# A change to a kernel

A Trainium2 kernel in Tile. Each change is traced through the code before it is run; then its result is given, and at the end why.

## The inputs

From the reference program:

~~~python
D_MODEL = 1024
BATCH = 1
SEQ = 1024
DEPTH = 1
GRID_W = 64
CTX_LEN = 256
N_MIXERS = 3
N_MOD = 6
NORM_EPS = 1e-6
FFN_HIDDEN = ((8 * D_MODEL + 3 * 256 - 1) // (3 * 256)) * 256
S5_GROUP_CH = 16
S5_GROUPS = D_MODEL // S5_GROUP_CH
S5_STATE = 64
SSD_D_INNER = 2 * D_MODEL
SSD_HEADDIM = 64
SSD_HEADS = SSD_D_INNER // SSD_HEADDIM
SSD_GROUPS = 8
SSD_HPG = SSD_HEADS // SSD_GROUPS
SSD_STATE = 128
SSD_CONV = 5
SSD_CHUNK = 128
SSD_BC_DIM = 2 * 2 * SSD_GROUPS * SSD_STATE
SSD_CONV_DIM = SSD_D_INNER + SSD_BC_DIM
SSD_IN_DIM = SSD_D_INNER + SSD_CONV_DIM + 2 * SSD_HEADS
NA_HEADS = 16
NA_HEAD_DIM = D_MODEL // NA_HEADS
NA_ROWS = 8
NA_COLS = 16
N_S5 = (DEPTH + N_MIXERS - 1) // N_MIXERS
N_SSD = (DEPTH + N_MIXERS - 2) // N_MIXERS
N_NA = (DEPTH + N_MIXERS - 3) // N_MIXERS
kernel_name = "hybrid_s5_ssd_natten_prefix_dit"
F32 = jnp.float32
~~~

The reference program's inputs, by name, type and shape:

~~~text
x: float32 [1, 1024, 1024]
c: float32 [1, 1024]
ctx: float32 [1, 256, 1024]
c_ctx: float32 [1024]
ada_w: float32 [1, 1024, 6144]
ada_b: float32 [1, 6144]
norm_mix: float32 [1, 1024]
norm_ffn: float32 [1, 1024]
norm_final: float32 [1024]
ffn_w1: float32 [1, 1024, 2816]
ffn_w3: float32 [1, 1024, 2816]
ffn_w2: float32 [1, 2816, 1024]
s5_lam_re: float32 [1, 2, 64, 64]
s5_lam_im: float32 [1, 2, 64, 64]
s5_log_step: float32 [1, 2, 64]
s5_b_re: float32 [1, 2, 64, 64, 16]
s5_b_im: float32 [1, 2, 64, 64, 16]
s5_c_re: float32 [1, 2, 64, 16, 64]
s5_c_im: float32 [1, 2, 64, 16, 64]
s5_d: float32 [1, 1024]
s5_w_glu: float32 [1, 1024, 1024]
s5_b_glu: float32 [1, 1024]
ssd_w_in: float32 [0, 1024, 8256]
ssd_conv_w: float32 [0, 5, 6144]
ssd_conv_b: float32 [0, 6144]
ssd_dt_bias: float32 [0, 2, 32]
ssd_a_log: float32 [0, 2, 32]
ssd_d: float32 [0, 32]
ssd_norm: float32 [0, 2048]
ssd_w_out: float32 [0, 2048, 1024]
na_w_qkv: float32 [0, 1024, 3072]
na_w_o: float32 [0, 1024, 1024]
na_rpb: float32 [0, 16, 15, 31]
~~~

## The kernel

This version passes the check below. Parts that the changes do not touch are left out, as marked.

~~~python
import math
from contextlib import ExitStack
from itertools import chain
import numpy as np
import concourse.bass as bass
import concourse.tile as tile
from concourse import mybir
F32 = mybir.dt.float32
R32 = mybir.dt.float32r
I32 = mybir.dt.int32
AF = mybir.ActivationFunctionType
OP = mybir.AluOpType
AX = mybir.AxisListType
P = 128
D = 1024
SEQ = 1024
CTX = 256
FH = 2816
NFT = FH // P
T = 8
G = 64
HC = 16
NS = 64
EPS = 1e-6
MAGIC = 12582912.0
HOWS = "PPPP PPEE PEEE EEEE"
ZEN = "VVSVSVSV"
# ... lines 28 to 36 left out
def s5_ffn_kernel(tc, a, out):
    nc = tc.nc
    V, S, E, PE, SY = nc.vector, nc.scalar, nc.gpsimd, nc.tensor, nc.sync
    ctx = ExitStack()
    with ctx:
        ctx.enter_context(tc.manual_schedule())
        sb = ctx.enter_context(tc.tile_pool(name="sb", bufs=1))
        def region(tag, kb, dt=F32):
            return sb.tile([P, int(kb * 256)], dt, tag=tag, name=tag)
        def view(reg, kb, shape, parts=P):
            off = int(round(kb * 256))
            n = int(np.prod(shape))
            v = reg[:parts, off:off + n]
            if len(shape) > 1:
                names = "abcdef"[:len(shape)]
                v = v.rearrange(f"p ({' '.join(names)}) -> p {' '.join(names)}",
                                **{k: d for k, d in zip(names, shape)})
            return v
        ENG = {"S": S, "V": V, "E": E}
        R0 = region("r0", 7)
        RA = region("ra", 80.5)
        RU = region("ru", 40)
        RC = [region(f"c{i}", 16) for i in range(4)]
        RXa, RXc = region("rxa", 8), region("rxc", 8)
        RW = region("rw", 6)
        def bc(ap, axis, n):
            sh = list(ap.shape)
            sh.insert(axis, n)
            return ap.unsqueeze(axis).to_broadcast(sh)
        def tt(o, x, y, op, eng=V):
            eng.tensor_tensor(out=o, in0=x, in1=y, op=op)
        def stt(o, x, s, y, op0, op1, eng=V):
            eng.scalar_tensor_tensor(out=o, in0=x, scalar=s, in1=y, op0=op0, op1=op1)
        def ts(o, x, s1, op0, s2=None, op1=None, eng=V):
            if op1 is None:
                eng.tensor_scalar(out=o, in0=x, scalar1=s1, scalar2=None, op0=op0)
            else:
                eng.tensor_scalar(out=o, in0=x, scalar1=s1, scalar2=s2, op0=op0, op1=op1)
        MUL, ADD, SUB = OP.mult, OP.add, OP.subtract
        pos = [0.0]
        def small(shape, parts=P):
            v = view(R0, pos[0], shape, parts)
            pos[0] += int(np.prod(shape)) / 256
            assert pos[0] <= 7, pos[0]
            return v
# ... lines 82 to 91 left out
        LS = small([2, 3, G])
        KD = small([2, 4, 2, HC])[:, 0]
# ... lines 94 to 98 left out
        STB = 20.125
        STQ = [view(RA, STB * q + 0.125, [160, 2, 16]) for q in range(4)]
        STE = view(RA, 0, [4, 161, 2, 16]).rearrange("p q c r e -> p c q r e")[:, 1:]
        U = view(RU, 0, [G, 160])
        Y = view(RU, 0, [8, T, P])
        CL = [view(r, 0, [2, 2, 8, T, HC]) for r in RC]
        dr = ctx.enter_context(tc.tile_pool(name="dram", bufs=1, space=bass.MemoryType.DRAM))
        psA = tc.tile_pool(name="psA", bufs=1, space=bass.MemoryType.PSUM, reuse_waits="tile")
        pA = psA.__enter__()
        def pool(name):
            p_ = tc.tile_pool(name=name, bufs=1, space=bass.MemoryType.PSUM, reuse_waits="tile")
            return p_, p_.__enter__()
        prow = pA.tile([P, 512], F32, tag="r3", name="prow")
        LTa = pA.tile([P, 512], F32, tag="r0", name="lta")
        LTb = pA.tile([P, 512], F32, tag="r1", name="ltb")
        lbt = pA.tile([P, 512], F32, tag="r4", name="lbt")
        V.memset(prow, 0.0)
        psW, pW = pool("psW")
        NW = [4]
        def pw(shape=(4, P)):
            return pW.tile([P] + list(shape), F32, tag="w", name="pw", bufs=NW[0])
        def pv2():
            return pW.tile([P, 2, 512], F32, tag="v", name="pv", bufs=2)
# ... lines 122 to 132 left out
        BXY = view(RC[0], 0, [2, 2, 2, 16, HC])
# ... lines 134 to 138 left out
        def ada1_load(h):
            for k in range(8):
                SY.dma_start(stage[h][k], adaw[k * P:(k + 1) * P, 0:2048].rearrange("p (b n) -> p b n", b=2)[:, :, 512 * h:512 * h + 512])
# ... lines 142 to 144 left out
        def ps_(i):
            return (LTa, lbt)[i // 8][:, G * (i % 8):G * (i % 8) + G]
        def t_(i):
            return view(RA, 0.75 + 0.25 * i, [G])
# ... lines 149 to 155 left out
        def ada1(h, *ks):
            for k in ks:
                for b in range(2):
                    i = 2 * b + h
                    PE.matmul(prow[32 * i:32 * i + 2], scs[:, k], stage[h][k][:, b], start=k == 0, stop=k == 7, tile_position=(0, 32 * i))
# ... lines 161 to 193 left out
        SC = [(-1) ** j / math.factorial(2 * j + 1) for j in range(7)]
        CC = [(-1) ** j / math.factorial(2 * j) for j in range(8)]
# ... lines 196 to 225 left out
        PWF = view(RXa, 0, [T, 2, 2, 32])
        PW = view(RA, 76.5, [8, 2, G])
        CP = view(RA, 5.5, [T, 2, G])
# ... lines 229 to 231 left out
        LQ = [t.rearrange("p (r e) -> p r e", e=G) for t in (LTa[:, 0:192], LTa[:, 192:384])]
# ... lines 233 to 245 left out
        def cmul(o, x, tmps=(LTa, view(RXc, 0, [256]))):
            m = x.shape[1]
            a_, b_ = (t[:, :128 * m].rearrange("p (m r n) -> p m r n", m=m, r=2) for t in tmps)
            yr, yi = (bc(bc(yb[:, i], 1, 2), 1, m) for i in range(2))
            tt(a_, x, yr, MUL)
            tt(b_, x[:, :, ::-1], yi, MUL)
            tt(o[:, :, 0], a_[:, :, 0], b_[:, :, 0], SUB)
            tt(o[:, :, 1], a_[:, :, 1], b_[:, :, 1], ADD)
        def dup(pt, src):
            for d in range(2):
                sl = slice(64 * d, 64 * d + 64)
                for j in range(2):
                    PE.matmul(pt[64 * j:64 * j + 64, :, sl], ident[:, sl], src(d), start=True, stop=True)
# ... lines 259 to 270 left out
        S.activation(rsb, rsb, AF.Sqrt, bias=epsc[:, 0:1], scale=1.0 / D)
        LB = view(RC[2], 8, [2, T, P])
        def lb_dup(d, i, pt):
            pt = pt.rearrange("p (s g) -> p s g", s=T)
            PE.matmul(pt, cid[:, d], CP[:, :, i] if d else CP[:, ::-1, i], start=True, stop=True)
            S.activation(LB[:, i, :, G * d:G * d + G], pt, AF.Copy, scale=sgn[:, 0:1] if i else 1.0)
# ... lines 277 to 279 left out
        ada1(0, *range(3, 8))
        psW.__exit__(None, None, None)
        psW, pW = pool("psV")
        def pw_mul(o, x, y):
            m = x.shape[1]
            a_, b_ = (view(RA, kb, [m, 2, G]) for kb in (42, 43))
            yr, yi = (bc(bc(y[:, i], 1, 2), 1, m) for i in range(2))
            tt(a_, x, yr, MUL, E)
            tt(b_, x[:, :, ::-1], yi, MUL, E)
            tt(o[:, :, 0], a_[:, :, 0], b_[:, :, 0], SUB, E)
            tt(o[:, :, 1], a_[:, :, 1], b_[:, :, 1], ADD, E)
        LH = view(RXc, 0, [2, 3, G])
        SQ = [LS[:, 0], view(RXa, 7.25, [3, G]), LH[:, 0], LH[:, 1], LS[:, 1]]
        def power8():
            pt = pv2()[:, 0, 0:128].rearrange("p (r q d e) -> p r q d e", r=2, q=8, d=2)
            for gp in range(2):
                for d in range(2):
                    sl = slice(64 * d, 64 * d + 64)
                    PE.matmul(pt[64 * gp:64 * gp + 64, :, :, d], ident[:, sl],
                              PW[:, 7].rearrange("p r (q e t) -> p r q e t", q=8, t=2)[:, :, :, :, gp], start=True, stop=True)
            pt = pt.rearrange("p r q d e -> p r (q d e)")
            S.copy(SQ[0][:, 0::2], pt)
            S.activation(SQ[0][:, 1], pt[:, 1], AF.Copy, scale=-1.0)
            S.copy(LQ[0], SQ[0])
# ... lines 304 to 316 left out
        def pw_full(n):
            pt = pv2()[:, 0].rearrange("p (t i d a) -> p t i d a", t=4, i=2, d=2)
            for gp in range(2):
                for d in range(2):
                    PE.matmul(pt[64 * gp:64 * gp + 64, :, :, d], ident[:, 64 * d:64 * d + 64], PW[:, 4 * n:4 * n + 4, :, gp::2],
                              start=True, stop=True)
            S.copy(PWF[:, 4 * n:4 * n + 4], pt)
        PMUL = (1, 3, 5, 6, 8, 10, 13)
        def bd(hb):
            return divmod((0, 2, 1, 3)[hb] if hb < 4 else hb, 2)
# ... lines 327 to 329 left out
        BB = view(RC[3], 8, [2, G, HC])
        def bls(hb):
            return BL1[hb % 5], BL2[hb % 3]
        def bl_make(hb, o2=None):
            if hb >= 16:
                return
            b, d = bd(hb)
            es = slice(64 * d + 8 * b, 64 * d + 8 * b + 8)
            for i in range(2):
                l_ = bc((LBP[hb][:, i] if hb in LBP else LB[:, i, :, es]).rearrange("p s g -> p g s"), 3, HC)
                tt(o2 if i and o2 is not None else bls(hb)[i], bc(BXY[:, b // 2 % 2, i, d, 8 * (b % 2):8 * (b % 2) + 8], 2, T), l_, MUL, E if hb in PMUL else V)
        LBP = {}
        def lb_psum(hb, eng=V):
            n, o = {0: (0, 0), 2: (0, 128), 4: (1, 384), 7: (0, 0), 9: (0, 128), 11: (1, 384), 12: (2, 384), 14: (0, 0),
                    15: (0, 128)}[hb]
            bank = (lbt, LTa, tq)[n]
            b, d = bd(hb)
            LBP[hb] = bank[:, o:o + 128].rearrange("p (i s g) -> p i s g", i=2, s=T)
            src = LB[:, :, :, 64 * d + 8 * b:64 * d + 8 * b + 8]
            if eng is S:
                S.copy(LBP[hb], src)
            else:
                eng.tensor_copy(LBP[hb], src)
        def bl_sum(hb):
            if 4 <= hb < 16:
                E.dma_start(bls(hb)[0], bls(hb)[1], accum_op=ADD)
            elif hb < 4:
                tt(bls(hb)[0], bls(hb)[0], bls(hb)[1], ADD, E)
        def bl_tr(hb, copy=True):
            b, d = bd(hb)
            t1 = bls(hb)[0]
            pt, w_ = pv2(), Win[hb % 3]
            for j in range(2):
                for i in range(4):
                    PE.transpose(pt[:, j, P * i:P * i + P], t1[:, 4 * j + i].rearrange("p s h -> p (s h)"), ident)
            if not copy:
                return pt, w_
            S.copy(w_.rearrange("p j i n -> p (j i n)"), pt.rearrange("p j n -> p (j n)"))
            bb_copy(hb)
        def bb_copy(hb):
            b, d = bd(hb)
            S.copy(BB[:, d, 8 * b:8 * b + 8], bls(hb)[0][:, :, 7 if d == 0 else 0])
        r4, mx = view(RA, 74, [4, P]), view(RA, 76, [2, 2, 32])
        def mix_rows():
            S.copy(r4, prow.rearrange("p (m n) -> p m n", m=4))
        def mix_turn():
            for m in range(4):
                PE.transpose(prow[:, P * m:P * m + P], r4[:, m], ident)
        def mix_scale(h):
            hs, pt = slice(4 * h, 4 * h + 4), prow.rearrange("p (m n) -> p m n", m=4)
            for r in range(2):
                tt(cb[:, r, :, hs], pt.rearrange("p m (b j q) -> p b j m q", b=2, j=2)[:, :, h, :, r], modb[:, 0:2, hs], ADD)
            stt(cb[:, :, 1, hs], cb[:, :, 1, hs], 1.0, bc(nrm[:, 0, hs], 1, 2), ADD, MUL)
            for r in range(2):
                tt(mx[:, r].rearrange("p b (j g) -> p b j g", g=T), bc(cb[:, r, :, hs], 3, T), bc(bc(msk, 1, 4), 1, 2), MUL)
        pcol = prow[:, 0:128].rearrange("p (r b g) -> p r b g", r=2, b=2)
        def mix_sel(h):
            PE.matmul(colp[:, :, 32 * h:32 * h + 32], sel, mx[:, 0], start=True, stop=True)
            PE.matmul(pcol, sel, mx, start=True, stop=True)
        def mix_cols(h, eng=V):
            o = cols[:, :, :, 32 * h:32 * h + 32]
            if eng is S:
                S.copy(o, pcol)
            else:
                eng.tensor_copy(o, pcol)
        def u_ctx(b):
            gs = slice(8 * b, 8 * b + 8)
            tt(Xc[:, gs], Xc[:, gs], bc(cols[:, 1, 1, gs], 2, 32), MUL, E)
            tt(Xc[:, gs], Xc[:, gs], bc(cols[:, 1, 0, gs], 2, 32), ADD, E)
        def rs_lat(b):
            if b < 8:
                gs = slice(8 * b, 8 * b + 8)
                tt(X[:, gs], X[:, gs], bc(rsp, 1, 8), MUL)
        def u_act(b, n0, n1):
            for g in range(8 * b + n0, 8 * b + n1):
                S.activation(X[:, g], X[:, g], AF.Identity, bias=cols[:, 0, 0, g:g + 1], scale=cols[:, 0, 1, g:g + 1])
        def u_lat(b, n0=0):
            gs = slice(8 * b + n0, 8 * b + 8)
            tt(X[:, gs], X[:, gs], bc(colp[:, 1, gs], 2, P), MUL)
            tt(X[:, gs], X[:, gs], bc(colp[:, 0, gs], 2, P), ADD)
# ... lines 410 to 413 left out
        stg = (stg + sl_ + (sx_ + stg[:4] + sl_) * 2 + (sx_ + stg[:4]) * 3)[:64]
        was = [max([j for j in range(i) if stg[j] is stg[i]], default=-1) for i in range(64)]
        ada_at = [0, 0]
        abr = view(RW, 4, [512], 8)
        SY.dma_start(abr, a["abr"])
        def ada_load(m):
            while ada_at[0] < min(64, m):
                i = ada_at[0]
                h, k, b = i // 32, i // 4 % 8, i % 4
                c0 = (2 + b) * D + 512 * h
                SY.dma_start(stg[i], adaw[k * P:(k + 1) * P, c0:c0 + 512])
                ada_at[0] += 1
        def ada(n):
            if ada_at[1] == 0:
                for b in range(4):
                    PE.matmul(pm[32 * b:32 * b + 2], ident[0:8, 2 * b:2 * b + 2], abr, start=True, stop=False, tile_position=(0, 32 * b))
            for i in range(ada_at[1], n):
                while ada_at[0] < 64 and was[ada_at[0]] < i:
                    ada_load(ada_at[0] + 1)
                h, k, b = i // 32, i // 4 % 8, i % 4
                PE.matmul(pm[32 * b:32 * b + 2], sc3[:, k, 1 - h:3 - h], stg[i], start=False, stop=i >= 60, tile_position=(0, 32 * b))
                ada_at[1] += 1
        tq = None
        V.reciprocal(rsp, rsx)
        rs_lat(0)
# ... lines 439 to 493 left out
        def rot_ops(dst, src, lq, e0, eng, tmps):
            n, ne = dst.shape[1], dst.shape[3]
            ta, tb = (t[:, :2 * n * ne].rearrange("p (s r e) -> p s r e", r=2, e=ne) for t in tmps)
            return [lambda: tt(ta, src, bc(bc(lq[:, 0, e0:e0 + ne], 1, 2), 1, n), MUL, eng),
                    lambda: tt(tb, src[:, :, ::-1], bc(lq[:, 1:3, e0:e0 + ne], 1, n), MUL, eng),
                    lambda: tt(dst, dst, ta, ADD, eng),
                    lambda: tt(dst, dst, tb, ADD, eng)]
        def rot(*args):
            for op in rot_ops(*args):
                op()
        def rots(*args):
            for a_ in args:
                rot(*a_, V, (LTb, lbt[:, 256:512]))
        ptmp = [view(RXc, 2 + i, [256]) for i in range(2)]
        def pair(hb, eng):
            b, d = bd(hb)
            e = 8 * (b % 2) + 4 * d
            st = STQ[b // 2][:, :, :, e:e + 4]
            a_ = (st[:, 33:96:2], st[:, 32:95:2], LQ[0] if eng is V else LS[:, 0], 16 * (b // 2) + e)
            if eng is V:
                rots(a_)
            else:
                rot(*a_, E, ptmp)
        def ctx_tree(q, ps, e0=0, e1=16, eng=V):
            st = STQ[q]
            for p in ps:
                w = 2 << p
                lq = SQ[p] if eng is E else LQ[p]
                a_ = (st[:, w - 1:32:w, :, e0:e1], st[:, w // 2 - 1:32:w, :, e0:e1], lq, 16 * q + e0)
                if eng is V:
                    rots(a_)
                else:
                    rot(*a_, E, ptmp)
        def products(ta, tb, src, lq):
            lq = lq.rearrange("p r (q e) -> p q r e", q=4)
            tt(ta, src, bc(lq[:, :, 0], 2, 2), MUL)
            tt(tb, src[:, :, ::-1], lq[:, :, 1:3], MUL)
        def ctx_last():
            ta, tb = (t[:, :128].rearrange("p (q r e) -> p q r e", r=2, q=4) for t in (LTb, tq))
            products(ta, tb, STE[:, 15], LQ[4])
            tt(STE[:, 31], STE[:, 31], ta, ADD)
            tt(STE[:, 31], STE[:, 31], tb, ADD)
        Cs = [view(RXc, kb, [2, 2, 2, 8, HC]) for kb in (4, 0)]
        def cs_load(q, eng=SY):
            eng.dma_start(Cs[q % 2], a["cxy"][:, q])
        def cs_sign(q):
            f = view(RXc, 4 - 4 * (q % 2), [1024])[:, 256:]
            S.activation(f, f, AF.Copy, scale=-1.0)
        MB = view(RXa, 0, [D])
        def cl_ops(q, part, ct, how):
            ri, d = divmod(part, 2)
            def prod(i, o, h=slice(0, 8), eng=E):
                tt(o, bc(Cs[q % 2][:, i, ri, d, h], 2, T),
                   bc(PWF[:, ::1 - 2 * d, i, d, 8 * q + h.start:8 * q + h.stop].rearrange("p t a -> p a t"), 3, HC), MUL, eng)
            def add():
                if how is PE:
                    for h in range(2):
                        hs, pc = slice(4 * h, 4 * h + 4), pw([512])
                        for i, src in enumerate((o, ct)):
                            PE.matmul(pc, ident, src[:, hs].rearrange("p g t h -> p (g t h)"), start=i == 0, stop=i == 1)
                        S.copy(o[:, hs].rearrange("p g t h -> p (g t h)"), pc)
                elif how is SY:
                    E.dma_start(o, ct, accum_op=ADD)
                else:
                    tt(o, o, ct, ADD, E)
            o = CL[q][:, ri, d]
            return [lambda: prod(0, o), lambda: prod(1, ct), add]
        PPAIR = (3, 5, 7, 8, 9, 11, 12, 13, 15)
        UACT = {1: (2, 0, 4), 2: (2, 4, 8), 3: (3, 0, 4), 4: (3, 4, 8)}
        UACT.update({6 + i: (4 + i // 2, 4 * (i % 2), 4 * (i % 2) + 4) for i in range(8)})
        UCTX = {1: 2, 3: 3, 6: 4, 7: 5, 9: 6, 11: 7}
        RSL = {0: 2, 1: 3, 3: 4, 5: 5, 6: 6, 8: 7}
        ADA1 = {0: (0, 1), 1: (2, 3, 4), 2: (5, 6, 7)}
        ADA2 = {10: 12, 11: 14, 12: 16, 13: 18, 15: 22}
        BLTR = {0: (), 1: (2, 3), 2: (4,)}
        CTREE = {4: [(0, [0], 0, 8)], 5: [(0, [0], 8, 16)], 6: [(0, [1, 2, 3])],
# ... lines 570 to 575 left out
        CLAT = {12: 1, 13: 1, 14: 2}
        for hb in range(16):
# ... lines 578 to 593 left out
            if hb == 4:
                mix_cols(1)
                tq = pA.tile([P, 512], F32, tag="r3", name="tq")
# ... lines 597 to 633 left out
            ada_load(ADA2.get(hb, 0))
        psW.__exit__(None, None, None)
        psW, pW = pool("psX")
        NW[0] = 3
        pm = pW.tile([P, 512], F32, tag="m", name="pm")
# ... lines 639 to 644 left out
        ltc = pA.tile([P, 512], F32, tag="r4", name="ltc")
# ... lines 646 to 648 left out
        def zeros(t):
            S.copy(t, cpk[:, 0:1].to_broadcast([P, 15 * HC]))
            return t
        kt = zeros(pA.tile([P, 15 * HC], F32, tag="r3", name="kt"))
        KX = [cpk[:, HC + P:HC + P + 15 * HC], cols.rearrange("p a b g -> p (a b g)")[:, 0:15 * HC]]
        KX += [view(RW, 4 + i, [15 * HC]) for i in range(2)]
        KQ = [view(RA, STB * (2 + i // 2) + 2 * (i % 2), [4, P]) for i in range(4)]
        KD_ = [dr.tile([P, 4, 15 * HC], F32, tag=f"kd{q}", name=f"kd{q}") for q in range(4)]
        BBn = [view(r, kb, [2, 2, 16, HC]) for r, kb in ((RC[3], 8), (RXa, 4))]
        def bb_turn(h):
            pts = []
            for ri in range(2):
                pt = pw([2, 16, HC])
                pts.append(pt)
                for gp in range(2):
                    ps = slice(64 * ri, 64 * ri + 64)
                    PE.matmul(pt[64 * gp:64 * gp + 64].rearrange("p d a h -> p (d a) h"), ident[ps, ps],
                              BB[ps, :, 32 * h + gp:32 * h + 32:2].rearrange("p d a h -> p d a h"), start=True, stop=True)
            return pts
        def bb_put(h, pts):
            for ri in range(2):
                S.copy(BBn[h][:, ri], pts[ri])
        def bb(q, d, ri, a_):
            return BBn[q // 2][:, ri, d, 8 * (q % 2) + a_]
        def k_mats(q, hq, kts):
            tiles = [(g_, 2 * gi + hq, kts[g_][32 * gi:32 * gi + HC], slice(64 * g_, 64 * g_ + 64), (64 * g_, 32 * gi))
                     for gi in range(4) for g_ in range(2)]
            for d, c0, c1, ts_ in ((1, 128, 240, slice(7, 0, -1)), (0, 0, 112, slice(6, None, -1))):
                for ri in range(2):
                    for g_, a_, kv, ps, tp in tiles:
# ... lines 679 to 692 left out
        def toeplitz(u):
            q, gi = divmod(u, 4)
            rows = KD_[q][32 * gi:32 * gi + HC]
            n = 15 * HC
            src = bass.AP(rows.tensor, rows.offset, [[HC, T], [n, 4 * HC], [1, P]])
            SY.dma_start(KQ[u % 4], src)
        def fill_ops(q, h, j):
            st = STQ[q][:, :, :, 8 * h:8 * h + 8]
            o = rot_ops(st[:, 32 + 8 * j:39 + 8 * j:2], st[:, 31 + 8 * j:38 + 8 * j:2], LQ[0], 16 * q + 8 * h, V, sf)
            return [o[0], o[2], o[1], o[3]]
        def scan():
            rest = []
            def one():
                if rest:
                    rest.pop(0)()
            def step(lq, i, o):
                products(st1, st2, STE[:, i], lq)
                tt(STE[:, o], st1, STE[:, o], ADD)
                one()
                tt(STE[:, o], st2, STE[:, o], ADD)
                one()
# ... lines 714 to 725 left out
        def fill(q, h, reg, kb):
            tmps = [view(reg, kb + i, [256]) for i in range(2)]
            st, c0 = STQ[q], 32 * h
            for e in (0, 8):
                rot(st[:, 32 + c0:63 + c0:2, :, e:e + 8], st[:, 31 + c0:62 + c0:2, :, e:e + 8], LS[:, 0], 16 * q + e, E, tmps)
        MBd = dr.tile([2, 2, 512], F32, tag="mbd", name="mbd")
# ... lines 732 to 747 left out
        def mod_row(i):
            SY.dma_start(MB, MBd[i:i + 1].rearrange("o h n -> o (h n)").to_broadcast([P, D]))
        def turned(k, half, hs, eng):
            e = 8 * (k % 2) + 4
            n = 128 if half == 2 else 64
            c1 = 94 if half == 0 else 158
            src = STQ[k // 2][:, c1:c1 - n:-1, :, e:e + 4]
            if eng is S:
                S.copy(hs, src)
            else:
                eng.tensor_copy(hs, src)
        def flat(t):
            return t.rearrange("p t h -> p (t h)")
        def yview(k, gp):
            return Y[:, k].rearrange("p t (a e h) -> p e a t h", e=2, h=HC)[:, gp]
        def states_mm(k, pts, half, hs, start):
            for a_ in range(4):
                for ri in range(2):
                    for d in range(2):
                        cs_ = slice(64 * (half ^ d), 64 * (half ^ d) + 64)
                        c0 = 31 + 64 * half
                        for gp in range(2):
                            ps = slice(64 * gp, 64 * gp + 64)
                            st = hs[ps, :, ri, a_] if d else STQ[k // 2][ps, c0:c0 + 64, ri, 8 * (k % 2) + a_]
                            PE.matmul(flat(pts[gp][cs_, a_]), st, flat(CL[k // 2][ps, ri, d, 4 * (k % 2) + a_]),
                                      start=start and ri == 0, stop=ri == 1 and (start or a_ == 3))
        def states_all(k, pts, hs):
            for a_ in range(4):
                for ri in range(2):
                    for d in range(2):
                        for c in range(2):
                            cs_ = slice(64 * c, 64 * c + 64)
                            for gp in range(2):
                                ps = slice(64 * gp, 64 * gp + 64)
                                st = hs[ps, cs_, ri, a_] if d else STQ[k // 2][ps, 31 + 64 * c:95 + 64 * c, ri, 8 * (k % 2) + a_]
                                PE.matmul(flat(pts[gp][cs_, a_]), st, flat(CL[k // 2][ps, ri, d, 4 * (k % 2) + a_]),
                                          start=False, stop=a_ + ri + d == 5)
        def x_mm(k, pool):
            pts = [pool([4, T, HC]) for _ in range(2)]
            for a_ in range(4):
                for gp in range(2):
                    g = 2 * a_ + gp
                    kq = KQ[(2 * k + g // 4) % 4][:, g % 4].rearrange("p (t h) -> p t h", t=T)[:, ::-1]
                    PE.matmul(pts[gp][:, a_], U[:, 8 * k + g, 32:160], kq, start=a_ == 0, stop=False)
            return pts
# ... lines 793 to 797 left out
        def run(prog):
            for w in prog.split():
# ... lines 800 to 851 left out
                elif op == "I":
                    if GH[0] is None:
                        GH[0] = tuple(view(region(t, 16, R32), 0, [4, 8, P]) for t in ("c1", "c0"))
                    late[i] = gt_hi(i, 0)
                elif op == "J":
                    gt_lo(i, 0, late[i])
                elif op == "W":
                    if not WR:
                        W0.append(region("c2", 16, R32))
                        WR.append((view(W0[0], 0, [8 * 256]), view(W0[0], 8, [8 * 256])))
                    v = slice(1024 * i, 1024 * i + 1024)
                    split(wr0[i], (WR[0][0][:, v], WR[0][1][:, v]), E, V)
# ... lines 864 to 874 left out
                elif op == "V":
                    GR.append(region("ra", 80.5, R32))
                    GH[1] = (view(GR[0], 0, [4, 8, P]), view(GR[0], 16, [4, 8, P]))
                    WR.extend((view(GR[0], kb, [8 * 256]), view(GR[0], kb + 8, [8 * 256])) for kb in (32, 48, 64))
# ... lines 879 to 881 left out
        KT = {}
        late, W0, WR, PZ, GH, GR = {}, [], [], {}, [None, None], []
        wr0 = [view(RXa, 4, [1024]), view(RW, 0, [1024])]
        bglu = view(RU, 32, [D])
        wraw = view(RXc, 0, [2048])
        def load_glu(cq):
            SY.dma_start(wraw, a["w_glu"][cq])
        def pe8(shape, tag="e", bufs=8):
            return pE.tile([P] + list(shape), F32, tag=tag, name="pe", bufs=bufs)
        def gt_hi(k, half, eng=S):
            pt = pe8([4, P])
            for i in range(4):
                PE.transpose(pt[:, i], Y[:, k, 4 * half + i], ident)
            if eng is S:
                S.copy(GH[half][0][:, :, k], pt)
            else:
                eng.tensor_copy(GH[half][0][:, :, k], pt)
            return pt
        def gt_lo(k, half, pt):
            h_, l_ = GH[half]
            tt(l_[:, :, k], pt, h_[:, :, k].bitcast(F32), SUB)
        def gt(k, half):
            gt_lo(k, half, gt_hi(k, half))
        def split(raw, hl, eng=V, ceng=S):
            if ceng is S:
                S.copy(hl[0], raw)
            else:
                ceng.tensor_copy(hl[0], raw)
            tt(hl[1], raw, hl[0].bitcast(F32), SUB, eng)
        def gh_(s):
            h_, l_ = GH[s // 4]
            return h_[:, s % 4], l_[:, s % 4]
        def gate(s, ks):
            y = Y[:, ks, s]
            n = y.shape[2] if len(y.shape) == 4 else 0
            g = MB.rearrange("p (k n) -> p k n", n=P)[:, ks]
            tt(y, y, bc(g, 2, n) if n else g, MUL, E)
        def glu_mm(cq, s, ks):
            wH, wL = (w.rearrange("p (k n) -> p k n", k=8) for w in WR[cq])
            h_, l_ = gh_(s)
            new = (cq, s) not in PZ
            if new:
                PZ[cq, s] = [pe8([256]), 0]
# ... lines 925 to 932 left out
        HOW = [[{"P": PE, "Y": SY, "E": E, "V": V}[c] for c in h] for h in HOWS.split()]
        run(PROG1)
        psW.__exit__(None, None, None)
        psA.__exit__(None, None, None)
        psE = tc.tile_pool(name="psE", bufs=1, space=bass.MemoryType.PSUM, reuse_waits="tile")
        pE = psE.__enter__()
# ... lines 939 to 944 left out
        TT = [[view(GR, 32 + 16 * i + 8 * j, [4, 4, P]) for j in range(2)] for i in range(3)]
        def glu_unit(cq, s, *others):
            def step():
                for g in others:
                    next(g, None)
            cs_ = slice(cq * 256, cq * 256 + 256)
            pz = glu_mm(cq, s, range(8))
# ... lines 952 to 959 left out
            step()
            S.activation(o, y, AF.Square, accum_out=ssq[:, s, cq:cq + 1])
            step()
        def gt_steps(k):
            pt = gt_hi(k, 1)
            yield
            yield
            yield
            gt_lo(k, 1, pt)
        def rsqrt(o, x, t):
            ts(x, x, 1.0 / D, MUL, EPS, ADD)
            ts(o.bitcast(I32), x.bitcast(I32), 1, OP.logical_shift_right, 0x7fffffff, OP.bitwise_xor)
            ts(o, o, 0.68 * 2.0 ** -65, MUL)
            for _ in range(3):
                tt(t, o, o, MUL)
                stt(t, t, -0.5, x, MUL, MUL)
                stt(o, t, 1.5, o, ADD, MUL)
        def rms_steps(s0, s1):
            sl = slice(s0, s1)
            yield
            V.tensor_reduce(ss2[:, sl], ssq[:, sl], AX.X, ADD)
            rsqrt(rt[:, sl], ss2[:, sl], rtt[:, sl])
            yield
        def h2s(s, tbs, kk, eng=V):
            if eng is V:
                ts(tbs[kk], Y[:, 4 * kk:4 * kk + 4, s], rt[:, s:s + 1], MUL)
            else:
                tt(tbs[kk], Y[:, 4 * kk:4 * kk + 4, s], bc(rt[:, s:s + 1].to_broadcast([P, P]), 1, 4), MUL, eng)
        def h2s_steps(s, tbs):
            for _ in range(3):
                yield
            h2s(s, tbs, 0, E)
            h2s(s, tbs, 1, E)
        def h2t_steps(s, pool, tbs, kk):
            h_, l_ = gh_(s)
            pt, tb, ks = pool([4, P]), tbs[kk], slice(4 * kk, 4 * kk + 4)
            for i in range(4):
                PE.transpose(pt[:, i], tb[:, i], ident)
            yield
            if kk:
                tb = pt
            for i in range(4):
                k = 4 * kk + i
                if kk:
                    ts(tb[:, i], pt[:, i], mod2[:, 1, k:k + 1], MUL, mod2[:, 0, k:k + 1], ADD)
                else:
                    S.activation(tb[:, i], pt[:, i], AF.Identity, bias=mod2[:, 0, k:k + 1], scale=mod2[:, 1, k:k + 1])
            yield
            S.copy(h_[:, ks], tb)
            yield
            tt(l_[:, ks], tb, h_[:, ks].bitcast(F32), SUB, V if kk else E)
        def together(*gens):
            gens = list(gens)
            while gens:
                for g in list(gens):
                    if next(g, g) is g:
                        gens.remove(g)
        def raw13(ft, a0=0, a1=4):
            SY.dma_start(wraw[:, 512 * a0:512 * a1], a["w13"][ft].rearrange("p w k n -> p (w k n)")[:, 512 * a0:512 * a1])
        tba = [[view(RXa, 4 * j + 2 * i, [4, P]) for i in range(2)] for j in range(2)]
        load_glu(3)
        for cq in range(4):
            for s in range(4):
                k = 4 * cq + s
                glu_unit(cq, s, *([gt_steps(k)] if cq < 2 else []))
                if cq < 2 and s % 2:
                    gate(slice(4, 8), slice(k - 1, k + 1))
                if cq == 0 and s in (1, 2):
                    v = slice(1024 * s - 1024, 1024 * s)
                    split(wr0[s - 1], (WR[2][0][:, v], WR[2][1][:, v]), E)
                if cq == 1 and s == 1:
                    split(wraw, WR[3], E)
                    raw13(0)
                if cq == 3:
                    SY.dma_start(xs[s], xr[:, s + 4])
        NPL = 2
        CNT = (((0, 0, 0, 0), (2, 2, 2, 0)), ((3, 3, 3, 3), (3, 2, 2, 0)))
        raw = wraw.rearrange("p (a n) -> p a n", a=4)
        ring = [[view(W0, 4 * i + 2 * j, [4, P]) for j in range(2)] for i in range(4)]
        OP_ = {}
        def t_split(o, x, eng):
            S.copy(o[0], x)
            tt(o[1], x, o[0].bitcast(F32), SUB, eng)
        def op_split(ft, j, x):
            o = ring[(4 * min(ft, NPL) + 7 * max(ft - NPL, 0) + j) % 4]
            OP_[ft, j] = o
            t_split([t.rearrange("p k n -> p (k n)") for t in o], x, E)
        RMS = {0: (0, 4), 8: (4, 6), 12: (6, 7)}
        for u in range(16):
            s, cq = 4 + u // 4, u % 4
            gens = []
            if u >= 2:
                j, kk = (u - 2) // 2, u % 2
                gens.append(h2t_steps(j, pe8, tba[j % 2], kk))
            if u in RMS:
                gens.append(rms_steps(*RMS[u]))
            if u % 2 == 0 and u < 14:
                gens.append(h2s_steps(u // 2, tba[u // 2 % 2]))
            glu_unit(cq, s, *gens)
            if u == 12:
                for j in range(4):
                    op_split(0, j, raw[:, j])
                raw13(1)
        together(rms_steps(7, 8))
        psE.__exit__(None, None, None)
        psF = tc.tile_pool(name="psF", bufs=1, space=bass.MemoryType.PSUM, reuse_waits="tile")
        pF = psF.__enter__()
        NPU = [2]
        def pf(shape):
            return pF.tile([P] + list(shape), F32, tag="dn", name="pd", bufs=4)
        def pu_():
            return pF.tile([P, 512], F32, tag="u", name="pu", bufs=NPU[0])
        def pt_():
            return pF.tile([P, 512], F32, tag="t", name="pt", bufs=2)
        w2r = [view(RU, 32, [D]), view(RW, 0, [D])]
        tmp = [view(r, kb + 2 * i, [512]) for r, kb in ((RU, 36), (RXa, 4)) for i in range(2)]
        G2 = region("c3", 16, R32)
        GB = [[view(g, kb + 4 * i, [D]) for i in range(4)] for g, kb in ((G2, 0), (GR, 32))]
        def gb(ft):
            return GB[ft == NFT - 1]
        def raw2(ft):
            SY.dma_start(w2r[ft % 2], a["w2"][ft * P:(ft + 1) * P])
        def gate2(ft, eng=V):
            tt(w2r[ft % 2], w2r[ft % 2], MB, MUL, eng)
        def load2(ft):
            gate2(ft)
            split(w2r[ft % 2], gb(ft)[2:], E)
        def mm3(pu, wh, wl, bh, bl, start, stop):
            PE.matmul(pu, wh, bh, start=start, stop=False)
            PE.matmul(pu, wh, bl, start=False, stop=False)
            PE.matmul(pu, wl, bh, start=False, stop=stop)
        def mm4(pu, w, b, start, stop):
            for k in range(4):
                mm3(pu, w[0][:, k], w[1][:, k], b[0][:, :, k], b[1][:, :, k], start and k == 0, stop and k == 3)
        def gate_up(ft, n, t):
            ns = slice(512 * n, 512 * n + 512)
            gh, gl = gb(ft)[:2]
            S.copy(gh[:, ns], t)
            tt(gl[:, ns], t, gh[:, ns].bitcast(F32), SUB)
        def up_plain(ft, n, rest, at={}):
            ps_ = []
            for q in range(4):
                j = (0, 2, 1, 3)[q] if n else q
                w, i = divmod(j, 2)
                if i == 0:
                    ps_.append(pf([512]) if ft else pu_())
                mm4(ps_[w], OP_[ft, j], bb_(i, n), i == 0, i == 1)
                if q == 1 + n:
                    t = tmp[n]
                    S.activation(t, ps_[0], AF.Silu)
                if q in at:
                    at[q]()
                if n and (ft + 1 < NPL or j < 2):
                    op_split(ft + 1, j, raw[:, j])
                for _ in range(CNT[ft][n][q]):
                    next(rest, None)
            tt(t, ps_[1], t, MUL)
            gate_up(ft, n, t)
        def bb_(i, j):
            return [t[:, :, 4 * i:4 * i + 4] for t in GH[j]]
        BV = [bb_(0, 0), bb_(1, 0), TT[0], TT[1], TT[2], bb_(1, 1), bb_(0, 1)]
        s5 = R0[:, S5:S5 + 512]
        def hl(x, s):
            return [t[:, s].rearrange("p k n -> p (k n)") for t in x]
        tf = [tmp[2], tmp[3], s5, R0[:, 0:512], R0[:, 1028:1540]]
        def f32s(x):
            return [t.bitcast(F32) for t in x]
        tq_, TSRC = [], [x for s in range(4) for x in ([(6, s)] if s < 2 else []) + [(0, s), (1, s)]]
        def t_next():
            while len(tq_) < 2 and TSRC:
                j, s = TSRC.pop(0)
                tq_.append(pt_())
                S.copy(tq_[-1], f32s(hl(BV[j], s))[0])
            return tq_.pop(0)
        def t3_steps(s, t, eng):
            b12, b22 = (f32s(hl(x, s)) for x in (BV[6], BV[5]))
            a_ = t
            if eng is V:
                a_ = t_next()
            tt(a_, b22[0], b12[0] if a_ is t else a_, SUB, eng)
            yield
            tt(a_, a_, b22[1], ADD, eng)
            yield
            tt(t, a_, b12[1], SUB, eng)
            t_split(hl(BV[3], s), t, E)
            yield
        def t24_steps(s, t3, t2, t4):
            b11, b21 = (f32s(hl(x, s)) for x in BV[:2])
            a_ = t_next()
            tt(a_, t3, a_, ADD)
            yield
            tt(t2, a_, b11[1], ADD)
            t_split(hl(BV[2], s), t2, E)
            yield
            a_ = t_next()
            tt(a_, t2, a_, SUB)
            yield
            tt(t4, a_, b21[1], SUB)
            t_split(hl(BV[4], s), t4, E)
            yield
        def t1_steps(s, t, eng):
            o = hl(BV[6], s)
            b11, b12 = f32s(hl(BV[0], s)), f32s(o)
            tt(t, b12[0], b11[0], SUB)
            yield
            tt(t, t, b12[1], ADD)
            yield
            tt(t, t, b11[1], SUB)
            t_split(o, t, eng)
            yield
        def prep(ft):
            tt(s5, raw[:, 2], raw[:, 3], ADD, E)
            tt(raw[:, 2], raw[:, 0], raw[:, 2], SUB, E)
            tt(raw[:, 0], s5, raw[:, 0], SUB, E)
            yield
            op_split(ft, 2, raw[:, 0])
            yield
            op_split(ft, 3, raw[:, 2])
            yield
            tt(raw[:, 1], raw[:, 1], raw[:, 0], SUB, E)
            raw13(ft + 1, 0, 1)
            yield
        def pd_(i):
            return ([XT[0][:, 0], XT[1][:, 0]] + UT[1:])[i % 5] if XT is not None else pu_() if i % 3 == 2 else pf([512])
        XT = None
        def down(fts, last, *others):
            for s in range(T):
                for n in range(2):
                    pd = pd_(2 * s + n)
                    x2 = Y[:, 4 * n:4 * n + 4, s]
                    ns = slice(512 * n, 512 * n + 512)
                    cs_ = slice(s * P, s * P + P)
                    for ft in fts:
                        g, w = gb(ft)[:2], gb(ft)[2:]
                        mm3(pd, g[0][:, cs_], g[1][:, cs_], w[0][:, ns], w[1][:, ns], ft == fts[0], ft == fts[-1])
                    tt(x2, pd.rearrange("p (k n) -> p k n", k=4), x2, ADD)
                    for g in others:
                        next(g, None)
                    if last:
                        if s and n == 0:
                            fin_rms(s - 1)
                        S.activation(junk2[:, n], x2, AF.Square, accum_out=ssq[:, s, n:n + 1])
                        if n == 0:
                            tt(xn[s % 4], x2, NFb[:, 0:4], MUL, E)
                if last and s:
                    fin_out(s - 1, 1)
                    if s == T - 1:
                        fin_rms(s)
                    fin_out(s - 1, 0)
            if last:
                fin_out(T - 1, 1)
                fin_out(T - 1, 0)
        NFb = view(RXc, 0, [8, P])
        junk2 = view(RXc, 4, [2, 4, P])
        xn = [view(r, kb + 2 * i, [4, P]) for r, kb in ((RU, 32), (RXa, 4)) for i in range(2)]
        def fin_rms(s):
            r = frs[:, s:s + 1]
            tt(r, ssq[:, s, 0:1], ssq[:, s, 1:2], ADD)
            S.activation(r, r, AF.Sqrt, bias=epsc[:, 0:1], scale=1.0 / D)
        def fin_out(s, n):
            r, ks = frs[:, s:s + 1], slice(4 * n, 4 * n + 4)
            o = Y[:, ks, s]
            if n:
                V.reciprocal(r, r)
                stt(o, o, r, NFb[:, ks], MUL, MUL)
            else:
                o = xn[s % 4]
                S.activation(o, o, AF.Copy, scale=r)
            SY.dma_start(out.rearrange("(c s) (k n) -> c s k n", s=T, n=P)[:, s, ks], o)
        h2s(7, tba[1], 0)
        h2s(7, tba[1], 1)
        mod_row(1)
        raw2(0)
        raw2(1)
        pf([512])
        pt_()
        rest = iter(())
        up_plain(0, 0, rest, {2: lambda: together(h2t_steps(7, pf, tba[1], 0), h2t_steps(7, pf, tba[1], 1))})
        load2(0)
        rest = chain(t3_steps(0, tf[0], V), t24_steps(0, tf[0], tf[1], tf[2]))
        up_plain(0, 1, rest)
        raw13(2)
        down([0], False, chain(rest, t3_steps(2, tf[3], E), t3_steps(3, tf[4], E)))
        rest = chain(t3_steps(1, tf[0], V), t24_steps(1, tf[0], tf[1], tf[2]), t24_steps(2, tf[3], tf[0], tf[1]),
                     t24_steps(3, tf[4], tf[2], tf[3]), *[t1_steps(s, tf[s % 2], V if s % 2 else E) for s in range(4)])
        load2(1)
        raw2(NPL)
        raw2(NPL + 1)
        up_plain(1, 0, rest)
        up_plain(1, 1, rest)
        psF.__exit__(None, None, None)
        psF = tc.tile_pool(name="psG", bufs=1, space=bass.MemoryType.PSUM, reuse_waits="tile")
        pF = psF.__enter__()
        XT = [pF.tile([P, 2, 512], F32, tag=f"x{i}", name=f"xt{i}") for i in range(2)]
        UT = [pF.tile([P, 512], F32, tag=f"u{i}", name=f"ut{i}") for i in range(4)]
        RG = [ring[i] for i in range(4)]
        GS = [[view(G2, 4 * i + 2 * j, [512]) for j in range(2)] for i in range(4)]
        rA, rB, rC = R0[:, 0:512], R0[:, 1028:1540], view(RW, 4, [512])
        t0, t1, t2, t3 = tmp
        WB = [[w[:, 512 * n:512 * n + 512] for n in range(2)] for w in w2r]
        def w2_op(i):
            (b11, b12), (b21, b22) = WB
            return {1: b11, 7: b12, 2: b21, 6: b12, 3: b22, 5: b11, 4: b21}[i]
        PAIRS = range(NPL, NFT - 2, 2)
        seq = []
        for f in list(PAIRS) + [NFT - 2]:
            U = [("U", f, j) for j in range(7)]
            if f == NPL:
                seq += U
            else:
                M = {j: ("D", f - 2, j) for j in range(2, 7)}
                seq += U[:3] + [M[6], M[2], M[5], M[3], U[3], M[4]] + U[4:]
            if f in PAIRS:
                U = [("U", f + 1, j) for j in range(7)]
                n = 4 if f == NPL else 1
                seq += U[:n] + [("D", f, 1)] + U[n:n + 2] + [("D", f, 7)] + U[n + 2:]
        seq += [("U", NFT - 1, j) for j in range(7)]
        def produce(i):
            if i >= len(seq):
                return
            kind, ft, j = seq[i]
            o = [t.rearrange("p k n -> p (k n)") for t in RG[i % 4]]
            if kind == "D":
                (b11, b12), (b21, b22) = WB
                t_split(o, w2_op(j), E)
                if j == 1:
                    tt(b11, b12, b11, SUB, E)
                    tt(b12, b22, b12, SUB, E)
                elif j == 7:
                    tt(b12, b22, b11, SUB, E)
                elif j == 2:
                    tt(b21, b21, b12, SUB, E)
                elif j == 5:
                    raw2(ft + 2)
                elif j == 4:
                    raw2(ft + 3)
                return
            more = ft + 1 < NFT
            if j == 1:
                tt(raw[:, 0], s5, raw[:, 0], SUB, E)
            t_split(o, (raw[:, 0], raw[:, 1], raw[:, 0], raw[:, 2], raw[:, 3], raw[:, 1], s5)[j], E)
            if j == 0:
                tt(s5, raw[:, 2], raw[:, 3], ADD, E)
                tt(raw[:, 2], raw[:, 0], raw[:, 2], SUB, E)
            elif j == 2:
                tt(raw[:, 1], raw[:, 1], raw[:, 0], SUB, E)
                if more:
                    raw13(ft + 1, 0, 1)
            elif j == 4 and more:
                raw13(ft + 1, 2, 4)
            elif j == 5 and more:
                raw13(ft + 1, 1, 2)
        UN = [sum(x[0] == "U" for x in seq[:i]) for i in range(len(seq))]
        def u_bank(i):
            return UT[UN[i] % 4]
        def u_mm(i):
            kind, ft, j = seq[i]
            mm4(u_bank(i), RG[i % 4], BV[j], True, True)
        def d_banks(i, j):
            if j in (2, 3):
                return [((UN[i] + s) % 4, UT[(UN[i] + s) % 4]) for s in range(4)]
            return [(s, XT[s // 2][:, s % 2]) for s in range(4)]
        def d_mm(i):
            kind, ft, j = seq[i]
            wh, wl = (t.rearrange("p k n -> p (k n)") for t in RG[i % 4])
            gh, gl = GS[{1: 0, 7: 1, 2: 0, 6: 1, 3: 2, 5: 3, 4: 0}[j]]
            for s, pd in d_banks(i, j):
                cs_ = slice(s * P, s * P + P)
                for n, (w, b) in enumerate(((gh, wh), (gh, wl), (gl, wh))):
                    PE.matmul(pd, w[:, cs_], b, start=j in (1, 2, 4) and n == 0, stop=n == 2,
                              skip_group_check=j not in (1, 2, 4))
        def d_adds(i, j):
            k0, s0, op = {1: (0, 0, ADD), 7: (4, 0, SUB), 6: (0, 4, ADD), 5: (4, 4, ADD), 2: (0, 0, ADD), 3: (4, 0, SUB),
                          4: (0, 4, ADD)}[j]
            if j in (2, 3):
                for s, pd in d_banks(i, j):
                    y = Y[:, k0:k0 + 4, s0 + s]
                    tt(y, y, pd.rearrange("p (k n) -> p k n", k=4), op)
            else:
                for h in range(2):
                    y = quad(k0, s0, h)
                    tt(y, y, XT[h].rearrange("p s (k n) -> p s k n", k=4), op)
        def quad(k0, s0, h):
            return Y[:, k0:k0 + 4, s0 + 2 * h:s0 + 2 * h + 2].rearrange("p k s n -> p s k n")
        def to_diff(k, h, op=SUB):
            tt(quad(4, 0, h), quad(4, 0, h), quad(k, k, h), op)
        def hi(o, x):
            S.copy(o[0], x)
        def lo(o, x, eng=V):
            tt(o[1], x, o[0].bitcast(F32), SUB, eng)
        def post_u(i, ft, j):
            pu, plain, f = u_bank(i), ft >= NFT - 2, ft % 2 == 0
            if j == 0:
                S.copy(t0, pu)
            elif j == 1:
                tt(t1, pu, t0, ADD)
                S.activation(t1, t1, AF.Silu)
            elif j == 2:
                tt(t0, pu, t0, ADD)
            elif j == 3:
                tt(t2, pu, t0, ADD)
            elif j == 4:
                tt(pu, t2, pu, SUB)
                if plain:
                    tt(t1, t1, pu, MUL)
                    gate_up(ft, 0, t1)
                else:
                    tt(pu, t1, pu, MUL)
# ... lines 1368 to 1391 left out
        def after_u(ft, j):
            if not (ft > NPL and ft <= NFT - 2 and ft % 2 == 0):
                return
            if j == 0:
                tt(rB, rB, t3, ADD)
                hi(GS[3], rB)
            elif j == 1:
                lo(GS[2], rC)
            elif j == 2:
                lo(GS[3], rB)
        def post_d(i, j):
            d_adds(i, j)
            if j == 1:
                lo(GS[1], rA)
            elif j == 2:
                hi(GS[0], t3)
            elif j == 3:
                lo(GS[0], t3)
        def t1_go():
            for _ in range(3):
                next(rest, None)
        DIFF = {(NPL, 5): (0, 0), (NPL + 1, 0): (0, 1), (NPL + 1, 3): (4, 0), (NPL + 1, 5): (4, 1),
                (NFT - 2, 4): (0, 0, ADD), (NFT - 2, 5): (0, 1, ADD), (NFT - 1, 1): (4, 0, ADD), (NFT - 1, 4): (4, 1, ADD)}
        LAST = {(NFT - 1, 1): (0, 0), (NFT - 1, 2): (0, 1), (NFT - 1, 3): (1, 0), (NFT - 1, 4): (1, 1)}
        u_mm(0)
        def gates():
            for ft in range(NPL, NPL + 2):
                for _ in range(4):
                    yield
                gate2(ft, E)
        down([NPL - 1], False, prep(NPL), gates())
        for i, (kind, ft, j) in enumerate(seq):
# ... lines 1424 to 1430 left out
            else:
                post_u(i, ft, j)
                after_u(ft, j)
                if j == 3 and ft > NPL and ft % 2 == 0:
                    gate2(ft)
            if kind == "U":
                if ft == NPL and j < 4:
                    t1_go()
                if (ft, j) in DIFF:
# ... lines 1440 to 1444 left out
        down([NFT - 2, NFT - 1], True)
        psF.__exit__(None, None, None)
_SHAPE = (1, SEQ, D)
def layouts(i):
# ... lines 1449 to 1453 left out
    pat = np.tile(np.eye(HC, dtype=np.float32), (8, 1))
# ... lines 1455 to 1457 left out
    sel = np.tile(np.eye(HC, dtype=np.float32), (8, 8))
# ... lines 1459 to 1485 left out
def kernel(**inputs):
# ... lines 1487 to 1490 left out
    for name, v in layouts(inputs).items():
        arrays[f"in_{name}"] = v
        aps[name] = nc.dram_tensor(f"in_{name}", v.shape, mybir.dt.from_np(v.dtype), kind="ExternalInput").ap()
    out = nc.dram_tensor("out_0", (SEQ, D), F32, kind="ExternalOutput").ap()
# ... lines 1495 to 1499 left out
~~~

## The check

Each version is built for the chip and then run in the instruction-level simulator with its race detector on. The run must end, and the outputs must be finite and agree with the reference within bounds. A version can fail by a data race, a semaphore race, a deadlock, NaN or inf, wrong values, a read of memory that it has not written, or a refusal by the build. The simulator fills memory that was never written with NaN and refuses most reads of bytes that still belong to an earlier tile. Tile gives a tile its slot at its first write; tiles of one tag take their slots in the order in which the code first writes them, while other ready work may be reordered; a deadlock over slots is found when the kernel is built. The race detector takes semaphore waits and drains, with what follows from them, as order. Queue order serves between TensorE's matmuls and transposes, except in the row-tile case below; on another engine it does not order a compute instruction's write after an earlier compute instruction's read, whatever the distance. It also counts as data races, when nothing orders them, two engines on one PSUM bank and 32-partition quadrant, reads included; two matmuls from different row tiles of one tiling mode into one bank and quadrant; and two Pool instructions in which different Q7 cores both read or both write the same 16 partitions, the cores being counted from each operand's start partition. A wait on an engine's compute instruction covers its earlier compute instructions. Most reads of SBUF or PSUM bytes last written under another tensor's name are refused, padding included.

## Change 1, to the kernel above

~~~diff
--- before.py
+++ after.py
@@ -1157,14 +1157,24 @@
             tt(t4, a_, b21[1], SUB)
             t_split(hl(BV[4], s), t4, E)
             yield
+        T1A = []
+        def t1_copy(s):
+            if s < 4 and len(T1A) == s:
+                T1A.append(pt_() if XT is None else XT[s // 2][:, s % 2])
+                S.copy(T1A[s], f32s(hl(BV[6], s))[0])
         def t1_steps(s, t, eng):
             o = hl(BV[6], s)
             b11, b12 = f32s(hl(BV[0], s)), f32s(o)
-            tt(t, b12[0], b11[0], SUB)
-            yield
-            tt(t, t, b12[1], ADD)
-            yield
-            tt(t, t, b11[1], SUB)
+            t1_copy(s)
+            a_ = T1A[s]
+            tt(a_, a_, b11[0], SUB)
+            yield
+            tt(a_, a_, b12[1], ADD)
+            yield
+            if XT is not None:
+                t1_copy(s + 1)
+            tt(t, a_, b11[1], SUB)
+            yield
             t_split(o, t, eng)
             yield
         def prep(ft):
~~~

### Trace

1. The diff, hunk by hunk.
   - It adds list `T1A` and `t1_copy(s)`. This takes a PSUM tile, `pt_()` (pool psF, tag "t", bufs 2) while `XT is None`, else a bank `XT[s // 2][:, s % 2]` of psG. It fills the tile by `S.copy` from the high half of `BV[6]`, row block s.
   - In `t1_steps`, the first two subtract/add operations now work in place on `a_ = T1A[s]` in PSUM.
   - Before the third operation, `t1_copy(s + 1)` runs when XT exists.
   - The third operation writes the SBUF scratch `t`, and a new `yield` stands between it and `t_split`. Each generator therefore yields 4 times instead of 3.

2. Shapes and engine rules. `hl(BV[6], s)` flattens `[4, P]` to `[P, 512]`; `f32s` makes it F32. `pt_()` is `[P, 512]` and `XT[i][:, j]` is `[P, 512]`, 2 KiB, one bank. `tt(a_, a_, b11[0], SUB)` has one PSUM input and one SBUF input on V. The Trainium skill's page on PSUM allows at most one PSUM tensor input on VectorE and wants 4-byte writes; both hold. `t_split(o, t, eng)` still takes SBUF `t`, so E never meets PSUM, including s=0 and s=2 where `eng` is E. Legal.

3. Does the extra yield leave work undone when `rest` is last advanced? The second chain has `t3_steps(1)` with 3 yields, three `t24_steps` with 4 each (15 together), then 4 times 4 = 16, total 31. `up_plain(1, ...)` calls next by `CNT[1]` = 3+3+3+3 and 3+2+2+0, that is 19. `t1_go` runs for j = 0..3 of ft = NPL with 3 each, 12. 19 + 12 = 31, so the last next reaches the yield after the `t_split` of s=3. Nothing is dropped.

4. Where does each generator stand?
   - Nexts 16 to 19: s=0 entirely, inside `up_plain(1, 1)` after q=1 and q=2.
   - j=0: nexts 20, 21, 22 are s=1 parts 1, 2, 3.
   - j=1: 23 is the split of s=1; 24, 25 are s=2 parts 1, 2.
   - j=2: 26, 27 finish s=2; 28 is s=3 part 1.
   - j=3: 29, 30, 31 finish s=3.

5. Does s=0 straddle the pools? All four of its parts are issued before `psF.__exit__`, while `XT` is None, so `T1A[0]` is a "t" tile and the `t1_copy(1)` in part 3 is skipped. s=1 begins after `XT = [...]`. Then `len(T1A) == 1` and the copy goes to `XT[0][:, 1]`. In part 3 of s=1, `t1_copy(2)` appends `XT[1][:, 0]`; when s=2 starts, `len(T1A)` is 3, so the call does nothing and `T1A[2]` is that bank. s=3 gets `XT[1][:, 1]`, and `t1_copy(4)` stops at `s < 4`. Every index exists and is filled first.

6. Can the "t" slots lock? `t_next` is called 1+2 times in the first chain and 1+6 in the second, 10 in all. `TSRC` holds 2+8 = 10 entries. `tq_` is therefore empty after the last `t24_steps(3)`, and every earlier "t" tile has its readers already written in the code. The extra bare `pt_()` is never written and holds no slot. `T1A[0]`'s first write waits only on earlier V reads, so no cycle arises.

7. Is `BV[6]` still needed in its original form when it is overwritten? In `up_plain(1, 1)` the order j = (0, 2, 1, 3) uses `bb_(0, 1)` at q=0 and q=1 only. Part 1 of s=0 comes at next 16, after the q=1 `mm4`, and its split at next 19, after q=2. Later reads at q=2, 3 are of `bb_(1, 1)`. The prefetched `t1_copy(s + 1)` reads row block s+1, and the split of s writes only block s. Original values are copied.

8. Is the new `BV[6]` ready for its consumer? `u_mm` of (NPL, 6) is seq index 6. Only `u_mm(0)` precedes the loop; the loop's issuing lines are left out. The work now ends at i=3 instead of i=2. The single `u_mm(0)` ahead of the loop is likely seq index 0 alone, which puts `u_mm(6)` at i=6.

9. The scratch names alias: `tf[0]` is `tmp[2]`, which is `t2`; `tf[1]` is `tmp[3]`, which is `t3`. Does the later schedule trample a live `t2`? `post_u` writes `t2` at j=3 (`tt(t2, pu, t0, ADD)`) and reads it at j=4. s=2 writes `tf[0]` at next 26 and its split reads it at 27, both at j=2. s=3 at j=3 uses only `tf[1]`, that is `t3`. The printed branches j=0..4 touch `t0, t1, t2` and not `t3`, and `after_u` returns at once for ft=NPL. Some of `post_u` is left out, from after j=4's printed part on, which comes after next 31. `t2` survives.

10. Who else uses the XT banks? `pd_` gives `XT[0][:, 0]` and `XT[1][:, 0]` to `down([NPL - 1], ...)`, which is fully written before the loop. The first D entry in seq stands after seven U of NPL and four of NPL+1, at index 11, with `start=j in (1, 2, 4)`. Its first matmul per bank overwrites, whatever ScalarE or VectorE left. U matmuls go to `UT`. The S prefetch into bank s+1 and the V operation on bank s are different banks (0/1 of XT[0], 0/1 of XT[1]); same-bank pairs are serialised by Tile's tracker. No unordered conflict appears.

11. V neighbours: part 2 reads what part 1 wrote in `a_`, and part 3 reads part 2. The Trainium skill's VectorE page says the drain does not make a same-engine read-after-write safe; these are plain tile accesses for which Tile emits the waits, and no critical section surrounds them. The write of `t` after E's and S's earlier split reads is tracked in the same way.

12. Values: (b12 high − b11 high) + b12 low − b11 low, the same order in fp32, with PSUM holding fp32. The result is unchanged.

13. Weighing: no fault was found. The riskiest new access is the later write of `tf[1]`/`tf[0]` against `post_u`'s `t3`/`t2`; nexts 26 and 27 at j=2 and the 31-to-31 count close it. The remaining doubt lies in the left-out loop lines. The forecast is a pass.

Verdict before the run: it passes the check (chance of passing: 90 in 100).

### Result

The version passed the check. It also gave the right result on a Trainium2 chip.

## Why change 1 passed

A near version deadlocked:

~~~text
DeadlockException: Deadlock detected!
  line 1504, in kernel: with tile.TileContext(nc) as tc:
~~~

From that version to this one:

~~~diff
--- before.py
+++ after.py
@@ -1172,5 +1172,6 @@
             tt(a_, a_, b12[1], ADD)
             yield
-            t1_copy(s + 1)
+            if XT is not None:
+                t1_copy(s + 1)
             tt(t, a_, b11[1], SUB)
             yield
~~~

The easiest place to break is the pool boundary between s=0 and s=1. The "t" tile for s=0 is filled at next 16 and last read at next 18, both before `psF.__exit__`. s=1 begins only at next 20, inside the `seq` loop, after `u_mm(0)` and all of `down([NPL - 1], ...)`. With `if XT is not None:`, `t1_copy(1)` is skipped at next 18, so s=1 gets `XT[0][:, 1]` from the new pool.

The near version lacks that guard. There the copy for s=1 goes to a `pt_()` tile of psF, whose V readers come at next 20 and later. psF has 4+2+2 = 8 banks and psG has 2·2+4 = 8, so psG reuses them all. `u_mm(0)` and `down` first write every psG tile (`UT[0]`, both `XT`, `UT[1:]`). One such TensorE write must wait for that old tile. Its readers stand on V behind `down`'s `tt(x2, pd..., x2, ADD)`, which wait on that blocked TensorE work. This closes the cycle. The message says only `Deadlock detected!` at the `TileContext` line, so the exact pair is likely, not named. The deciding rule comes from the code with the check's slot rules: under `manual_schedule`, a tile of a closed pool must have its last reader issued before work on that reader's engine that waits on its bank's next tile.

The trace in hindsight. The forecast was right. Step 5 found the deciding fact: at s=0 "the `t1_copy(1)` in part 3 is skipped", so no psF tile crosses the exit; step 6 showed the earlier "t" readers are issued. Neither said what the skip prevents. Step 13 put the riskiest access at `tf[1]`/`tf[0]` instead of at the pool boundary. Step 10 is false in "0/1 of XT[0]": `XT[0][:, 0]` is never in `T1A`; the copy/compute pairs are `XT[0][:, 1]` with `XT[1][:, 0]`, then `XT[1][:, 0]` with `XT[1][:, 1]`. The counts 31, 19, 12, 10 and index 11 recount correctly. Step 8's place for `u_mm(6)` was a guess over left-out loop lines; the two passing runs settle the result there, not that guess.

To carry over. When generator steps that prefetch a PSUM tile straddle a pool exit, count the nexts to place each tile's last reader. Under `manual_schedule`, if it is issued after the next pool's first writes to the same banks, on an engine that must first consume those writes, the build finds a slot cycle.
